# A change to a kernel

A Trainium2 kernel in Tile. Each change is traced through the code before it is run; then its result is given, and at the end why.

## The inputs

From the reference program:

~~~python
D_MODEL = 1024
BATCH = 1
SEQ = 256
DEPTH = 2
GRID_W = 64
CTX_LEN = 256
EPS = 1e-6
MIX_WIDTH = 1024
GMLP_CHUNK = 128
GMLP_GROUPS = 4
GMLP_GROUP_DIM = 128
GMLP_WIDTH = GMLP_GROUPS * GMLP_GROUP_DIM
HGRN_HEADS = 4
HGRN_EXPAND = 128
HGRN_HEAD_V = 128
HGRN_WIDTH = HGRN_HEADS * HGRN_HEAD_V
EVEN_IN = 2 * GMLP_WIDTH + 5 * HGRN_WIDTH
GDN_HEADS = 4
GDN_HEAD_DIM = 128
GDN_WIDTH = GDN_HEADS * GDN_HEAD_DIM
GDN_CONV = 5
MLA_HEADS = 8
MLA_NOPE = 64
MLA_ROPE = 32
MLA_V = 64
MLA_Q_RANK = 256
MLA_KV_RANK = 128
MLA_WIDTH = MLA_HEADS * MLA_V
MLA_SCALE = (MLA_NOPE + MLA_ROPE) ** -0.5
ODD_IN = 4 * GDN_WIDTH + 4 * GDN_HEADS + MLA_Q_RANK + MLA_KV_RANK + MLA_ROPE
ROPE_THETA = 10000.0
ATTN_BLOCK = 128
SCAN_CHUNK = 64
N_GROUPS = 4
EXPERTS_PER_GROUP = 8
N_EXPERTS = N_GROUPS * EXPERTS_PER_GROUP
TOP_K = 2
EXPERT_FF = 512
MOE_BLOCK = 256
kernel_name = 'hybrid_gmlp_hgrn2_gdn_mla_hmoe_trunk'
~~~

The reference program's inputs, by name, type and shape:

~~~text
x: float32 [1, 256, 1024]
c: float32 [1, 1024]
ctx: float32 [1, 256, 1024]
c_ctx: float32 [1024]
ada_w: float32 [2, 1024, 6144]
ada_b: float32 [2, 6144]
norm_mix_w: float32 [2, 1024]
norm_ffn_w: float32 [2, 1024]
even_w_in: float32 [1, 1024, 3584]
even_w_out: float32 [1, 1024, 1024]
gmlp_norm_w: float32 [1, 512]
gmlp_ws: float32 [1, 4, 128, 128]
gmlp_bs: float32 [1, 4, 128]
hgrn_lb_logits: float32 [2, 3, 512]
hgrn_norm_w: float32 [1, 512]
odd_w_in: float32 [1, 1024, 2480]
odd_w_out: float32 [1, 1024, 1024]
gdn_conv_w: float32 [1, 5, 1536]
gdn_a_log: float32 [1, 2, 4]
gdn_dt_bias: float32 [1, 2, 4]
gdn_norm_w: float32 [1, 128]
mla_q_norm_w: float32 [1, 256]
mla_wq_up: float32 [1, 256, 768]
mla_kv_norm_w: float32 [1, 128]
mla_wkv_up: float32 [1, 128, 1024]
mla_qk_norm_q: float32 [1, 96]
mla_qk_norm_k: float32 [1, 96]
router_group_w: float32 [2, 1024, 4]
router_group_b: float32 [2, 4]
router_expert_w: float32 [2, 1024, 32]
router_expert_b: float32 [2, 32]
moe_w_gate: float32 [2, 32, 1024, 512]
moe_w_up: float32 [2, 32, 1024, 512]
moe_w_down: float32 [2, 32, 512, 1024]
~~~

## The kernel

This version passes the check below. Parts that the changes do not touch are left out, as marked.

~~~python
from contextlib import ExitStack
import numpy as np
import concourse.bass as bass
import concourse.tile as tile
from concourse import mybir
from concourse.bass import ds
import concourse._compat as _compat
def _warn_once_fixed(msg, *args, **kwargs):
    kwargs.pop("level", None)
    pass
_compat.warn_once_per_call_stack = _warn_once_fixed
_compat.log.warn_once_per_call_stack = _warn_once_fixed
try:
    import concourse.bass as _b
    _b.log.warn_once_per_call_stack = _warn_once_fixed
except Exception:
    pass
F32 = mybir.dt.float32
F32R = mybir.dt.float32r
BF = mybir.dt.bfloat16
F16 = mybir.dt.float16
I32 = mybir.dt.int32
U8 = mybir.dt.uint8
AF = mybir.ActivationFunctionType
OP = mybir.AluOpType
AX = mybir.AxisListType
PSUM = bass.MemoryType.PSUM
D = 1024
NE = 32
FF = 512
CAP = 64
# ... lines 32 to 38 stand in the diff
    return ap.bitcast(F32)
class Trunk:
    def __init__(self, tc, ins, out, nw=12):
        self.tc = tc
        self.nc = tc.nc
        self.ins = ins
        self.out = out
        self.nw = nw
        self.lo_eng = [tc.nc.vector]
        self.n = 0
    def uid(self, s):
        self.n += 1
        return f"{s}{self.n}"
    def consts(self, pool):
        nc = self.nc
        it = pool.tile([128, 128], F32, name="c_it")
        nc.gpsimd.iota(it, pattern=[[1, 128]], base=0, channel_multiplier=-1,
                       allow_small_or_imprecise_dtypes=True)
        self.ident = pool.tile([128, 128], F32, name="c_ident")
        nc.vector.tensor_scalar(self.ident, it, 0.0, None, op0=OP.is_equal)
        self.iota = it
        self.tri_bf = pool.tile([128, 128], BF, name="c_tri")
        nc.vector.tensor_scalar(self.tri_bf, it, 0.0, None, op0=OP.is_gt)
        self.ones_bf = pool.tile([128, 128], BF, name="c_ones")
        nc.vector.memset(self.ones_bf, 1.0)
        self.slotrow = pool.tile([128, GRP, CAP], F32, name="c_srow")
        nc.gpsimd.iota(self.slotrow, pattern=[[0, GRP], [1, CAP]], base=1, channel_multiplier=0,
                       allow_small_or_imprecise_dtypes=True)
        self.slotp = pool.tile([128, 1], F32, name="c_slotp")
        for h in range(2):
            nc.gpsimd.iota(self.slotp[64 * h:64 * h + 64], pattern=[[0, 1]], base=1, channel_multiplier=1,
                           allow_small_or_imprecise_dtypes=True)
        self.eps = pool.tile([128, 1], F32, name="c_eps")
        nc.vector.memset(self.eps, 1e-6)
        self.desc = pool.tile([128, 8], F32, name="c_desc")
        nc.gpsimd.iota(self.desc, pattern=[[-1, 8]], base=8, channel_multiplier=0,
                       allow_small_or_imprecise_dtypes=True)
        self.tie = pool.tile([128, 8, 8], F32, name="c_tie")
        nc.vector.memset(self.tie, 0.0)
        for e in range(1, 8):
            nc.vector.memset(self.tie[:, e, 0:e], 1.0)
        self.erow = pool.tile([128, 32], F32, name="c_erow")
        nc.gpsimd.iota(self.erow, pattern=[[1, 32]], base=0, channel_multiplier=0,
                       allow_small_or_imprecise_dtypes=True)
    def wload(self, src, shape):
        w = self.wpool.tile([128, 2048], F32, name="w")
        v = w
        if len(shape) == 3:
            v = w[:, 0:shape[1] * shape[2]].rearrange("p (a b) -> p a b", a=shape[1])
        self.nc.sync.dma_start(v, src)
        return v
    def split(self, src):
        nc = self.nc
        hi = self.whpool.tile([128, 1024], F32R, name="wh", bufs=2)
        n = src.shape[1] * src.shape[2]
        lo = self.whpool.tile([128, 1024], F32R, name="wl", bufs=2)
        hv, lv = [x[:, 0:n].rearrange("p (a b) -> p a b", a=src.shape[1]) for x in (hi, lo)]
        nc.scalar.activation(hv, src, AF.Copy)
        self.lo_eng[0].tensor_tensor(lv, src, f32(hv), op=OP.subtract)
        self.lo_eng = self.lo_eng[1:] + self.lo_eng[:1]
        return hv, lv
    def mm3(self, ps, a, b, start, stop):
        mm = self.nc.tensor.matmul
        mm(ps, a[0], b[0], start=start, stop=False)
        mm(ps, a[0], b[1], start=False, stop=False)
        mm(ps, a[1], b[0], start=False, stop=stop)
    def eload(self, src, shape):
        n = len(self.epools)
        p, name = self.epools[self.ecount % n]
        self.ecount += 1
        w = p.tile([128, 2048], F32, name=name)
        self.nc.sync.dma_start(w.rearrange("p (a b) -> p a b", a=shape[1]), src)
        return w.rearrange("p (a b) -> p a b", a=shape[1])
    def expert_loads(self, l, es):
        out = [([], [], []) for e in es]
        def loads():
            for e, (G, U, W) in zip(es, out):
                g = self.ins["moe_w_gate"][l, e].rearrange("(p c) f -> p c f", c=8)
                u = self.ins["moe_w_up"][l, e].rearrange("(p c) f -> p c f", c=8)
                for h in range(2):
# ... lines 119 to 130 left out
        for _ in loads:
            pass
        return out
    def route_tile(self, t, before, lg, ohg, rank, selb, pr, pool):
        nc = self.nc
        g4, e32 = lg[:, t, 0:4], lg[:, t, 4:36].rearrange("p (g e) -> p g e", g=4)
        mg = pool.tile([128, 1], F32, name="r_mg", bufs=2)
        nc.vector.tensor_reduce(mg, g4, axis=AX.X, op=OP.max)
        a = e32[:, :, :, None].to_broadcast([128, 4, 8, 8])
        b = e32[:, :, None, :].to_broadcast([128, 4, 8, 8])
        gt = pool.tile([128, 4, 8, 8], F32, name="r_gt", bufs=2)
        eq = pool.tile([128, 4, 8, 8], F32, name="r_eq", bufs=2)
        nc.vector.tensor_tensor(eq, b, a, op=OP.is_equal)
        sg = pool.tile([128, 4], F32, name="r_sg", bufs=2)
        nc.vector.scalar_tensor_tensor(sg, g4, mg, self.desc[:, 4:8], op0=OP.is_equal, op1=OP.mult)
        nc.vector.tensor_tensor(gt, b, a, op=OP.is_gt)
        rg = pool.tile([128, 1], F32, name="r_rg", bufs=2)
        nc.vector.tensor_reduce(rg, sg, axis=AX.X, op=OP.max)
        nc.vector.tensor_tensor(eq, eq, self.tie[:, None].to_broadcast([128, 4, 8, 8]), op=OP.mult)
        nc.vector.tensor_scalar(ohg[:, t], sg, rg, None, op0=OP.is_equal)
        nc.vector.tensor_add(gt, gt, eq)
        nc.vector.tensor_reduce(rank[:, t], gt, axis=AX.X, op=OP.add)
        nc.vector.scalar_tensor_tensor(selb[:, t].rearrange("p (g e) -> p g e", g=4), rank[:, t], 1.5,
                                       ohg[:, t, :, None].to_broadcast([128, 4, 8]), op0=OP.is_lt, op1=OP.mult)
        for i, tt in enumerate(before):
            nc.tensor.matmul(pr[:, 32 * t:32 * t + 32], self.ones_bf, selb[:, tt], start=(i == 0), stop=False)
        nc.tensor.matmul(pr[:, 32 * t:32 * t + 32], self.tri_bf, selb[:, t], start=not before, stop=True)
    def route_end(self, NT, lg, ohg, rank, selb, pr, keep, pool, psum):
        nc = self.nc
        pos, whl, counts, posT = keep
        cnt = pr[:, 256:288]
        for t in range(NT):
            nc.tensor.matmul(cnt, self.ones_bf, selb[:, t], start=(t == 0), stop=(t == NT - 1))
        nc.vector.scalar_tensor_tensor(pos, pr[:, 0:NT * 32].rearrange("p (t e) -> p t e", t=NT), 1.0, selb, op0=OP.add,
                                       op1=OP.mult)
        nc.vector.tensor_copy(counts, cnt)
        ptp = psum.tile([128, 512], F32, name="mx", bufs=2)
        for t in range(NT):
            nc.tensor.transpose(ptp[0:32, t * 128:(t + 1) * 128], pos[:, t], self.ident)
        nc.scalar.activation(posT, ptp[0:32, 0:NT * 128], AF.Copy)
    def route_weights(self, NT, lg, ohg, rank, whl, pool):
        nc = self.nc
        sh = [128, NT, 4, 8]
        e32 = lg[:, :, 4:36].rearrange("p t (g e) -> p t g e", g=4)
        oh, m, w = [], [], []
        for k in range(2):
            o = pool.tile(sh, F32, name=f"r_oh{k}")
            for t in range(NT):
                nc.vector.scalar_tensor_tensor(o[:, t], rank[:, t], float(k), ohg[:, t, :, None].to_broadcast([128, 4, 8]),
                                               op0=OP.is_equal, op1=OP.mult)
            v = pool.tile(sh, F32, name=f"r_v{k}")
            nc.vector.tensor_tensor(v, o, e32, op=OP.mult)
            x = pool.tile([128, NT], F32, name=f"r_m{k}")
            nc.vector.tensor_reduce(x, v.rearrange("p t g e -> p t (g e)"), axis=AX.X, op=OP.add)
            oh.append(o)
            m.append(x)
        g4 = lg[:, :, 0:4]
        mg = pool.tile([128, NT], F32, name="r_mgw")
        nc.vector.tensor_reduce(mg, g4, axis=AX.X, op=OP.max)
        eg = pool.tile([128, NT, 4], F32, name="r_eg")
        nc.vector.tensor_tensor(eg, g4, mg[:, :, None].to_broadcast([128, NT, 4]), op=OP.subtract)
        nc.scalar.activation(eg, eg, AF.Exp)
        d = pool.tile([128, NT], F32, name="r_d")
        nc.vector.tensor_sub(d, m[1], m[0])
        nc.scalar.activation(d, d, AF.Exp)
        pg = pool.tile([128, NT], F32, name="r_pg")
        nc.vector.tensor_reduce(pg, eg, axis=AX.X, op=OP.add)
        nc.vector.scalar_tensor_tensor(pg, d, 1.0, pg, op0=OP.add, op1=OP.mult)
        nc.vector.reciprocal(pg, pg)
        w2 = pool.tile([128, NT], F32, name="r_w2")
        nc.vector.tensor_mul(w2, pg, d)
        wt = pool.tile(sh, F32, name="r_wt")
        wt2 = pool.tile(sh, F32, name="r_wt2")
        nc.vector.tensor_tensor(wt, oh[0], pg[:, :, None, None].to_broadcast(sh), op=OP.mult)
        nc.vector.tensor_tensor(wt2, oh[1], w2[:, :, None, None].to_broadcast(sh), op=OP.mult)
        nc.vector.tensor_add(wt, wt, wt2)
        wt = wt.rearrange("p t g e -> p t (g e)")
        nc.vector.tensor_copy(whl[:, :, 0:32], wt)
        nc.vector.tensor_tensor(whl[:, :, 32:64], wt, f32(whl[:, :, 0:32]), op=OP.subtract)
    def gather(self, NT, h2h, h2l, whl, gt, ne):
# ... lines 211 to 217 stand in the diff
                c = 2 * c2 + k
                i = 0
                for t in range(NT):
                    for src in (h2h, h2l):
                        nc.tensor.matmul(ps[:, k, :N], src[:, t, c, :], gt[t], start=(i == 0),
                                         stop=(i == 2 * NT - 1))
                        i += 1
            if self.slot_mods is None:
                nc.scalar.activation(xT[:, 2 * c2:2 * c2 + 2, :], ps[:, :, :N], AF.Copy)
            else:
                A, B = self.slot_mods
                for k in range(2):
                    c = 2 * c2 + k
                    nc.vector.tensor_scalar(xT[:, c], ps[:, k, :N], A[:, 0, c:c + 1], B[:, 0, c:c + 1], op0=OP.mult, op1=OP.add)
        pw = self.mps.tile([128, 512], F32, name="mx", bufs=1)
        for t in range(NT):
            nc.tensor.matmul(pw[0:R, :N], whl[:, t, :], gt[t], start=(t == 0), stop=(t == NT - 1))
        wrow = self.mp.tile([64, GRP * CAP], F32, name="wrow", bufs=2)[0:R, :N]
        nc.scalar.activation(wrow, pw[0:R, :N], AF.Copy)
        return xT, wrow
    def slot_weights(self, wrow, slots, M, cols):
        nc = self.nc
        R = wrow.shape[0]
        ptw = self.mps.tile([128, 512], F32, name="mx", bufs=1)
        nc.tensor.transpose(ptw[:M, 0:R], wrow[:, slots:slots + M], self.ident[0:R, 0:R])
        ws = self.mp.tile([128, 1], F32, name="ws", bufs=2)
        wl = self.mp.tile([128, 64], F32, name="wl", bufs=2)
        nc.vector.tensor_copy(wl[:M, 0:R], ptw[:M, 0:R])
        for j, (a, b) in enumerate(cols):
            r = slice(64 * j, 64 * j + 64)
            nc.vector.tensor_add(ws[r], wl[r, a:a + 1], wl[r, b:b + 1])
        return ws
    def experts(self, pair_w, xT, slots, ws, posbc, NT, x_sb, mx5):
        nc = self.nc
        ne = len(pair_w)
        M = ne * CAP
        T = NT * 128
        S = self.mp.tile([128, 512], F32R, name="S", bufs=2)
        nc.vector.tensor_scalar(S[:M, :T], posbc, self.slotp[:M], None, op0=OP.is_equal)
        a = self.mp.tile([128, 512], F32, name="a", bufs=2)
        for j, (G, U, W) in enumerate(pair_w):
            gu = self.mps.tile([128, 512], F32, name="gu", bufs=2)
            g, u = gu[64 * j:64 * j + 64], gu[64 - 64 * j:128 - 64 * j]
            xs = xT[:, :, slots + j * CAP:slots + (j + 1) * CAP]
            for c in range(8):
                nc.tensor.matmul(g, xs[:, c, :], G[c // 4][:, c % 4, :], start=(c == 0), stop=(c == 7))
                nc.tensor.matmul(u, xs[:, c, :], U[c // 4][:, c % 4, :], start=(c == 0), stop=(c == 7))
            sg = self.mp.tile([128, 512], F32, name="sg", bufs=1)
            nc.scalar.activation(sg[64 * j:64 * j + 64], g, AF.Silu)
            nc.vector.tensor_mul(a[64 * j:64 * j + 64], sg[64 * j:64 * j + 64], u)
        pt = self.mps.tile([128, 512], F32, name="mx", bufs=1)
        for c in range(4):
            nc.tensor.transpose(pt[:, c * M:(c + 1) * M], a[:M, c * 128:(c + 1) * 128], self.ident[:M, :M])
        aT = self.mp.tile([128, 4, M], F32, name="aT", bufs=2)
        nc.vector.tensor_copy(aT, pt[:, :4 * M].rearrange("p (c m) -> p c m", c=4))
        ys = []
        for h in range(2):
            y = self.mps.tile([128, 512], F32, name="y", bufs=2)
            for c in range(4):
                for j, (G, U, W) in enumerate(pair_w):
                    nc.tensor.matmul(y[64 * j:64 * j + 64], aT[:, c, 64 * j:64 * j + 64],
                                     W[c // 2][:, c % 2, 512 * h:512 * h + 512], start=(c == 0), stop=(c == 3))
            yh = self.mp.tile([128, 512], F32R, name=f"yh{h}", bufs=1)
            yl = self.mp.tile([128, 512], F32R, name=f"yl{h}", bufs=1)
            nc.scalar.activation(yh[:M], y[:M], AF.Copy, scale=ws[:M])
            nc.vector.scalar_tensor_tensor(yl[:M], y[:M], ws[:M], f32(yh[:M]), op0=OP.mult, op1=OP.subtract)
            ys.append((yh, yl))
        for t in range(NT):
            s = S[:M, t * 128:(t + 1) * 128]
            for h, (yh, yl) in enumerate(ys):
                p = self.mps.tile([128, 512], F32, name="sc", bufs=2)
                nc.tensor.matmul(p, s, yh[:M], start=True, stop=False)
                nc.tensor.matmul(p, s, yl[:M], start=False, stop=True)
                tm = self.mp.tile([128, 512], F32, name="tm", bufs=2)
                nc.vector.tensor_mul(tm, p, mx5[t // 2][:, 512 * h:512 * h + 512])
                xv = x_sb[:, t, 512 * h:512 * h + 512]
                (nc.gpsimd if h else nc.vector).tensor_add(xv, xv, tm)
    def moe_weights(self, l):
        self.W, self.seq = {}, []
        for e in range(0, NE, 2):
            (self.W[e], self.W[e + 1]), loads = self.expert_loads(l, [e, e + 1])
            self.seq.append(loads)
        self.ahead = (x for loads in self.seq for x in loads)
        for _ in range(len(self.epools)):
            next(self.ahead)
    def moe(self, l, NT, h2h, h2l, pos, whl, ov, first, posT, x_sb, mx5, early):
        nc, tc = self.nc, self.tc
        T = NT * 128
        W, seq = self.W, self.seq
        for g in range(NE // GRP):
            gt = []
            for t in range(NT):
                x = self.mp.tile([128, GRP, CAP], F32R, name="gt", bufs=4)
                nc.vector.tensor_tensor(x, self.slotrow, pos[:, t, g * GRP:(g + 1) * GRP, None]
                                        .to_broadcast([128, GRP, CAP]), op=OP.is_equal)
                gt.append(x.rearrange("p a b -> p (a b)"))
            xT, wrow = self.gather(NT, h2h, h2l, whl, gt, GRP)
            if g == 0:
                if first:
                    ei = self.mp.tile([128, 1], I32, name="ov_e0")
                    px = self.mp.tile([128, NT], F32, name="ov_p0")
                    wx = self.mp.tile([128, NT, 2], F32, name="ov_w0")
                    self.overflow_block(0, NT, ov[0], self.running_sum(ov[0], self.mp), pos, whl, self.mp, (ei, px, wx))
                for p, loads in enumerate(seq):
                    for _ in loads:
                        pass
                    if first and p == 2:
                        e = nc.sync.value_load(ei[0:1, 0:1], min_val=0, max_val=31)
                        WX, = self.load_experts(l, [e])
            for p in range(GRP // 2):
                e = g * GRP + 2 * p
                pb = self.mps.tile([128, 512], F32, name="mx", bufs=1)
                sr = self.mp.tile([32, 2, CAP], F32R, name="sr", bufs=2)
                nc.gpsimd.tensor_copy(sr, self.ident[0:32, e:e + 2, None].to_broadcast([32, 2, CAP]))
                nc.tensor.matmul(pb[:, :T], sr.rearrange("p a b -> p (a b)"), posT, start=True, stop=True)
                ws = self.slot_weights(wrow, 2 * p * CAP, 2 * CAP, [(e, 32 + e), (e + 1, 33 + e)])
                self.experts([W[e], W[e + 1]], xT, 2 * p * CAP, ws, pb[:, :T], NT, x_sb, mx5)
                if first and e == 4:
                    self.extra_block(WX, px, wx, NT, h2h, h2l, x_sb, mx5)
        early()
        self.epools = self.epools[NW:]
        self.ecount = 0
        self.overflow(l, NT, h2h, h2l, pos, whl, ov, first, x_sb, mx5)
    def overflow_list(self, NT, counts, pool):
        nc = self.nc
        KB = NT * 128 // CAP
        thr = pool.tile([128, KB], F32, name="ov_thr")
        nc.gpsimd.iota(thr, pattern=[[CAP, KB]], base=CAP, channel_multiplier=0, allow_small_or_imprecise_dtypes=True)
        cmp = pool.tile([128, 32, KB], F32, name="ov_cmp")
        nc.vector.tensor_tensor(cmp, counts[:, :, None].to_broadcast([128, 32, KB]),
                                thr[:, None, :].to_broadcast([128, 32, KB]), op=OP.is_gt)
        ext = pool.tile([128, 32], F32, name="ov_ext")
        nc.vector.tensor_reduce(ext, cmp, axis=AX.X, op=OP.add)
        tot = pool.tile([128, 1], F32, name="ov_tot")
        nc.vector.tensor_reduce(tot, ext, axis=AX.X, op=OP.add)
        nxi = pool.tile([128, 1], I32, name="ov_nxi")
        nc.vector.tensor_copy(nxi, tot)
        return ext, nxi
    def running_sum(self, ext, pool):
        nc = self.nc
        cum = ext
        for s in (1, 2, 4, 8, 16):
            c2 = pool.tile([128, 32], F32, name="ov_cum2", bufs=2)
            nc.vector.tensor_copy(c2[:, 0:s], cum[:, 0:s])
            nc.vector.tensor_add(c2[:, s:], cum[:, s:], cum[:, :32 - s])
            cum = c2
        return cum
    def overflow_block(self, i, NT, ext, cum, pos, whl, pool, out):
        nc = self.nc
        oh = pool.tile([128, 32], F32, name="ov_oh", bufs=2)
        be = pool.tile([128, 2], F32, name="ov_be", bufs=2)
        jk = pool.tile([128, NT, 32], F32, name="ov_jk", bufs=2)
        ei, px, wx = out
        nc.vector.tensor_scalar(oh, cum, float(i), None, op0=OP.is_le)
        nc.vector.tensor_reduce(be[:, 0:1], oh, axis=AX.X, op=OP.add)
        nc.vector.tensor_mul(oh, oh, ext)
        nc.vector.tensor_reduce(be[:, 1:2], oh, axis=AX.X, op=OP.add)
        nc.vector.tensor_scalar(be[:, 1:2], be[:, 1:2], -float(CAP), float(CAP * (i + 1)), op0=OP.mult, op1=OP.add)
# ... lines 376 to 384 left out
    def extra_block(self, W, px, wx, NT, h2h, h2l, x_sb, mx5):
        nc, mp = self.nc, self.mp
        T = NT * 128
        w2 = mp.tile([128, NT, 2], F32R, name="ov_w2")
        nc.vector.tensor_copy(w2, wx)
        gt = []
        pb = self.mps.tile([128, 512], F32, name="mx", bufs=1)
        for t in range(NT):
            x = mp.tile([128, GRP, CAP], F32R, name="gt", bufs=4)
# ... lines 394 to 396 left out
        S = mp.tile([128, 512], F32, name="ov_S")
        nc.scalar.activation(S[0:64, :T], pb[0:64, :T], AF.Copy)
        xT, wrow = self.gather(NT, h2h, h2l, w2, gt, 1)
        ws = self.slot_weights(wrow, 0, CAP, [(0, 1)])
        self.experts([W], xT, 0, ws, S[0:64, :T], NT, x_sb, mx5)
    def overflow(self, l, NT, h2h, h2l, pos, whl, ov, first, x_sb, mx5):
        nc, tc, mp = self.nc, self.tc, self.mp
        ext, nxi = ov
        MAXB = 2 * NT * 128 // CAP
        n_blk = nc.values_load(nxi[0:1, 0:1], min_val=0, max_val=MAXB)
        with tc.If(n_blk > first):
            cum = self.running_sum(ext, mp)
            ei = mp.tile([128, MAXB], I32, name="ov_ei")
            px = mp.tile([128, NT, MAXB], F32, name="ov_px")
            wx = mp.tile([128, NT, 2, MAXB], F32, name="ov_wx")
            for i in range(first, MAXB):
                self.overflow_block(i, NT, ext, cum, pos, whl, mp, (ei[:, i:i + 1], px[:, :, i], wx[:, :, :, i]))
            with tc.For_i(first, n_blk, 1) as i:
                e = nc.sync.value_load(ei[0:1, ds(i, 1)], min_val=0, max_val=31)
                W, = self.load_experts(l, [e])
                pc = mp.tile([128, NT], F32, name="ov_pc")
                nc.vector.tensor_copy(pc, px[:, :, ds(i, 1)].rearrange("p t o -> p (t o)"))
                wc = mp.tile([128, NT, 2], F32, name="ov_wc")
# ... lines 420 to 567 left out
    def hgrn_consts(self, pool, mpool, stage, mask):
        nc = self.nc
        self.M, self.Ml, self.C, self.Cl = [], [], [], []
# ... lines 571 to 573 left out
        for d in range(2):
# ... lines 575 to 578 left out
            self.M.append(m)
# ... lines 580 to 614 left out
    def proj_blocks(self, hT, W, tiles, acc, n=512, fill=None, pre=()):
# ... lines 616 to 667 left out
    def hgrn(self, qT, kk, lfh, lfl, V, sgw, recT, ylast, pool, epool, psum):
# ... lines 669 to 673 left out
        def exps(t, st):
            E = []
            for d in range(2):
                e = epool.tile([128, 4, 2, 128], F32, name=f"E{d}", bufs=2)
                for hp in range(2):
                    ps = psum.tile([128, 2, 256], F32, name="ex", bufs=2)
                    for h in range(2):
                        sl = slice((2 * hp + h) * 128, (2 * hp + h) * 128 + 128)
                        nc.tensor.matmul(ps[:, h], lfh[d][:, t, sl],
                                         self.M[d][:, 2 * st:2 * st + 2].rearrange("p a b -> p (a b)"),
# ... lines 684 to 800 left out
    def even_mixer(self, ada, cat, S, fill, mods):
# ... lines 802 to 804 left out
        with tc.tile_pool(reuse_waits="tile", name="ev", bufs=1) as keep:
# ... lines 806 to 811 left out
            with tc.tile_pool(reuse_waits="tile", name="evh", bufs=1) as hTp, \
                    tc.tile_pool(reuse_waits="tile", name="evps", bufs=1, space=PSUM) as psum, ExitStack() as pst:
# ... lines 814 to 872 left out
            with tc.tile_pool(reuse_waits="tile", name="hg", bufs=1) as pool, tc.tile_pool(reuse_waits="tile", name="hgps", bufs=1, space=PSUM) as psum:
                with tc.tile_pool(reuse_waits="tile", name="hgc", bufs=1) as hc:
                    self.hgrn_consts(hc, pool, S["M"], S["mask"])
# ... lines 876 to 879 left out
    def even_stream(self, key, hh):
        if key == "M":
# ... lines 882 to 890 left out
    def out_proj(self, NT, catT, W, mx2, x_sb, pool, psum, done, late):
        nc = self.nc
        for s in reversed(range(NT // 2)):
# ... lines 894 to 909 left out
            for i in range(2):
                t = 2 * s + i
                for h in range(2):
                    tm = pool.tile([128, 512], F32, name="otm", bufs=2)
                    nc.vector.tensor_mul(tm, ps[i, h], mx2[s][:, 512 * h:512 * h + 512])
                    xv = x_sb[:, t, 512 * h:512 * h + 512]
                    (nc.gpsimd if h else nc.vector).tensor_add(xv, xv, tm)
# ... lines 917 to 935 left out
    def ffn_logits(self, t, x, rwA, cst, lg, pool, psum):
        nc = self.nc
        xT = pool.tile([128, 8, 128], F32, name="xTt", bufs=2)
        xc = x.rearrange("p (k c) -> p c k", c=8)
        for c4 in range(2):
# ... lines 941 to 943 left out
            nc.scalar.activation(xT[:, 4 * c4:4 * c4 + 4], ps, AF.Copy)
# ... lines 945 to 947 left out
        for c in range(8):
            nc.tensor.matmul(pl, xT[:, c], rwA[:, t // 2, c], start=(c == 0), stop=(c == 7))
# ... lines 950 to 989 left out
    def odd_mixer(self, ada, x_sb, x_done, S):
        nc, tc, ins = self.nc, self.tc, self.ins
        NT = 4
        held = ExitStack()
# ... lines 994 to 1015 left out
        with tc.tile_pool(reuse_waits="tile", name="odx", bufs=1) as xp:
# ... lines 1017 to 1121 left out
        with tc.tile_pool(reuse_waits="tile", name="gd2", bufs=1, side="right") as p2, tc.tile_pool(reuse_waits="tile", name="mla", bufs=1) as mp, \
                tc.tile_pool(reuse_waits="tile", name="gdps", bufs=1, space=PSUM) as psum:
            mqT = mp.tile([96, 8, 256], F32, name="mqT")
            mkT = mp.tile([96, 8, 512], F32, name="mkT")
            vv = mp.tile([128, NT, 8, 64], F32, name="mvv")
            with tc.tile_pool(reuse_waits="tile", name="mla1", bufs=1) as p1:
# ... lines 1128 to 1133 left out
            with tc.tile_pool(reuse_waits="tile", name="mla2", bufs=1) as p1:
# ... lines 1135 to 1235 left out
        S = [None, None]
# ... lines 1237 to 1345 left out
                pt = psum.tile([128, 4, 128], F32, name="at", bufs=2)
# ... lines 1347 to 1353 left out
                ps = psum.tile([128, 512], F32, name="at", bufs=2)
# ... lines 1355 to 1363 left out
                ps = psum.tile([128, 4, 128], F32, name="at", bufs=2)
# ... lines 1365 to 1375 left out
            po = psum.tile([128, 256], F32, name="at", bufs=2)
# ... lines 1377 to 1381 left out
                    ps = psum.tile([128, 512], F32, name="at", bufs=2)
# ... lines 1383 to 1392 left out
                    pt = psum.tile([128, 4, 128], F32, name="at", bufs=2)
# ... lines 1394 to 1412 left out
def hgrn_tables():
    i = np.arange(128)
    M = np.zeros((128, 2, 8, 128), np.float32)
    mask = np.zeros((128, 8, 128), np.float32)
    t = i[:, None]
    for k, s in enumerate((0, 64, 32, 16, 8, 4, 2, 1)):
        if s == 0:
            M[:, 0, k] = t <= i
            M[:, 1, k] = t >= i
# ... lines 1422 to 1424 left out
        M[:, 0, k] = (t >= np.minimum(i + 1, mid)) & (t <= np.maximum(i, mid - 1))
        M[:, 1, k] = (t >= np.minimum(i, mid)) & (t <= np.maximum(i - 1, mid - 1))
        x = t ^ i
        mask[:, k] = (x >= s) & (x < 2 * s)
    return M.reshape(128, 2048), mask
def build(tc, ins, out):
# ... lines 1431 to 1443 left out
    S = {}
# ... lines 1445 to 1449 left out
    held = ExitStack()
# ... lines 1451 to 1463 left out
        S[key] = []
# ... lines 1465 to 1467 left out
    S["M"] = K.even_stream("M", 0)
# ... lines 1469 to 1472 left out
    with tc.tile_pool(reuse_waits="tile", name="adps", bufs=1, space=PSUM) as aps:
# ... lines 1474 to 1491 left out
    for l in range(2):
# ... lines 1493 to 1512 left out
        with tc.tile_pool(reuse_waits="tile", name="po", bufs=1) as pp, tc.tile_pool(reuse_waits="tile", name="pops", bufs=1, space=PSUM) as pps:
# ... lines 1514 to 1539 left out
            with tc.tile_pool(reuse_waits="tile", name="ow", bufs=2, side="right") as K.whpool:
# ... lines 1541 to 1551 left out
        if NZ[l]:
            wz = wst.enter_context(tc.tile_pool(reuse_waits="tile", name="wz", bufs=NZ[l], side="right"))
            K.epools = K.epools + [(wz, "wz")] * NZ[l]
            for i in range(NZ[l]):
                K.ecount = NW + NX[l] + i
                next(K.ahead)
        with tc.tile_pool(reuse_waits="tile", name="mo", bufs=1) as K.mp, \
                tc.tile_pool(reuse_waits="tile", name="mops", bufs=1, space=PSUM) as K.mps:
            K.slot_mods = K.ffc[1] if l else None
            ov = K.overflow_list(NT, counts, K.mp)
# ... lines 1562 to 1597 left out
~~~

## The check

Each version is built for the chip and then run in the instruction-level simulator with its race detector on. The run must end, and the outputs must be finite and agree with the reference within bounds. A version can fail by a data race, a semaphore race, a deadlock, NaN or inf, wrong values, a read of memory that it has not written, or a refusal by the build. The simulator fills memory that was never written with NaN and refuses most reads of bytes that still belong to an earlier tile. Tile gives a tile its slot at its first write; tiles of one tag take their slots in the order in which the code first writes them, while other ready work may be reordered; a deadlock over slots is found when the kernel is built.

## Change 1, to the kernel above

~~~diff
--- before.py
+++ after.py
@@ -32,7 +32,7 @@
 GRP = 4
 NW = 5
 NX = (5, 9)
-NZ = (0, 0)
+NZ = (1, 1)
 ADA_STEPS = 2
 ADA_C = (8, 0, 1, 2, 3, 4, 5, 6, 7)
 def f32(ap):
@@ -211,7 +211,7 @@
         nc = self.nc
         N = ne * CAP
         R = whl.shape[2]
-        xT = self.mp.tile([128, 8, GRP * CAP], F32, name="xT", bufs=2)[:, :, :N]
+        xT = self.mp.tile([128, 8, GRP * CAP], F32, name="xT", bufs=1)[:, :, :N]
         for c2 in range(4):
             ps = self.mps.tile([128, 512], F32, name="xg", bufs=1).rearrange("p (k n) -> p k n", k=2)
             for k in range(2):
~~~

### Trace

1. The diff, hunk by hunk.
 - `NZ = (0, 0)` becomes `(1, 1)`: in both layers `if NZ[l]:` now runs; it opens pool "wz" (SBUF, side "right", `bufs=NZ[l]` = 1, tag "wz"), appends one entry to `K.epools`, sets `K.ecount` and pulls one more load from `K.ahead`.
 - `xT` in `gather`: tag "xT" of pool "mo" goes from 2 slots to 1; shape [128, 8, 256] F32.

2. Space. One "w" tile is [128, 2048] F32 = 8192 bytes per partition. One "xT" slot is 8·256·4 = 8192 bytes per partition. Pool "mo" shrinks by 8192, pool "wz" adds 8192. While both are open the sum is unchanged. "wz" is opened just before "mo"; whether anything else is live between the two openings that is closed by "mo" time cannot be seen, but the adjacent lines show none: `with tc.tile_pool(... name="mo" ...)` follows at once. The size trade is exact. Side "right" against other right-side pools: "ow" is closed by its `with` before this point, if the block's indentation is as printed.

3. Is the epool index consistent? `eload` computes `self.epools[self.ecount % n]` with n the current length. With NW = 5 and NX = (5, 9), before the block n is presumably NW + NX[l] = 10 or 14, since the code uses `K.ecount = NW + NX[l] + i`. After appending, n = 11 or 15. For l = 0: `K.ecount = 10`, 10 % 11 = 10, the new entry; `ecount` becomes 11, and the following load takes 11 % 11 = 0. For l = 1: 14 % 15 = 14, then 15 % 15 = 0. The rotation continues at the oldest slot, as it should.

4. How many loads preceded? `moe_weights` does `for _ in range(len(self.epools)): next(self.ahead)`. If it is called with 10 pools, ten loads are done; the eleventh goes to wz. Whether it is called when n is NW only, and extended similarly for NX, is in left-out lines; the constant `NW + NX[l]` fits either. Slot i holds load i, and each reuse waits for the matmuls of the earlier tile.

5. Does each `next` do exactly one `eload`? The body is left out; the loop over `_ in range(len(self.epools))` gives one yield per pool, so one load per yield is consistent.

6. Deadlock over the weight slots: in `moe`, at g == 0, `for p, loads in enumerate(seq): for _ in loads: pass` exhausts all loads before the experts are written. Per expert pair there are 2 × (2 + 2 + 2) = 12 loads by G[c // 4], U[c // 4], W[c // 2]. `eload` writes wait on earlier slots' readers that the code issues later. All loads are on `nc.sync`; they wait on PE readers. With 11 slots the thirteenth load waits for load 2's readers, which lie in the first pair. Does the first pair need a load behind a blocked one? For pair 0, load 11 (of 0 to 11) reuses slot 0, released after expert 0's gate matmuls, if gate loads come first. The matmuls of expert j=0 need G, U only, then j=1. This held at 10 slots in layer 0; 11 is weaker pressure.

7. The extra block with `first`: at p == 2, `value_load` then `load_experts(l, [e])` places 6 loads after pair 2's, consumed after `e == 4`. Load order equals use order. The count modulo 11 or 15 does not alter this; different tags "w…" and "wz" rotate singly. Each has one slot per entry if entries are per slot.

8. End of `moe`: `self.epools = self.epools[NW:]`, `self.ecount = 0`, then `overflow` loads with the rest: 6 entries for l = 0, 10 for l = 1. `load_experts(l, [e])` issues six loads. With 6 entries including wz, each expert's tiles have their own slot. The pool wz must still be open then: `wst.enter_context` is on a stack whose close is left out. The same stack appears to serve this purpose.

9. Now xT with one slot. Writers: `gather`, four `c2` copies. Readers: `experts` matmuls of the same group. Group g+1's `gather` is written after both pairs of g, so the slot's release needs only earlier code. But the extra block: `if first and e == 4` lies in the loop over p with g = 1, p = 0 (e = 4 = 1·4 + 0). At that point group 1's xT is still to be read by p = 1 (e = 6).

10. Does that close a cycle? `extra_block` calls `self.gather(NT, h2h, h2l, w2, gt, 1)`, which allocates the same tag "xT" and first writes it there. With one slot, that write waits for release of group 1's xT. The release depends on all accessors, among them `self.experts([W[6], W[7]], xT, ...)`, whose matmuls come later in code. Are those matmuls free to be issued ahead? They use PSUM tags "gu", "mx", with slots first written in code order: "mx" (`bufs=1`) for pair e=6's `pb` comes after the extra block's "mx" tiles `pw`, `ptw`, `pt`. The "gu" tile of e = 6 is first written after the extra expert's "gu", whose matmul needs the extra xT.

11. So the extra xT waits for the e = 6 matmuls, and those wait their turn in tag "gu" behind the extra expert's `gu`, which reads the extra xT. With two slots, as before, the extra xT took the second. The cycle exists wherever `first` is true; some layer passing first=1 is in left-out lines, yet the extra code and `range(first, MAXB)` exist for it.

12. Forecast: steps 9 to 11 give a slot cycle on every schedule, found at build, ahead of any run-time effect. Space is the other doubt, and it balances.

Verdict before the run: it deadlocks (chance of passing: 5 in 100).

### Result

The version deadlocked.

~~~text
DeadlockException: Deadlock detected!
Tile sr_5014 (needed by I-5015, InstTensorCopy from kernel.py::331) is waiting for a slot of tag 'sr' (without tag= or offset=, a tile's tag is its name) of pool 'mo' (bufs=2); all of that tag's slots are held by sr_4656, sr_4879.
Tile gt_4790 (needed by I-4791, InstTensorTensor from kernel.py::311) is waiting for a slot of tag 'gt' (without tag= or offset=, a tile's tag is its name) of pool 'mo' (bufs=4); all of that tag's slots are held by gt_4459, gt_4462, gt_4465, gt_4468.
Tile wx_3665 (needed by I-3666, InstDMACopy from kernel.py::110) is waiting for a slot of tag 'wx' (without tag= or offset=, a tile's tag is its name) of pool 'wx' (bufs=5); all of that tag's slots are held by wx_3643, wx_3645, wx_3647, wx_3649, wx_3651.
Tile xg_4492 (needed by I-4493, InstMatmult from kernel.py::222) is waiting for a slot of tag 'xg' (without tag= or offset=, a tile's tag is its name) of pool 'mops' (bufs=1); all of that tag's slots are held by xg_4474.
Tile xT_4473 (needed by I-4491, InstActivation from kernel.py::226) is waiting for a slot of tag 'xT' (without tag= or offset=, a tile's tag is its name) of pool 'mo' (bufs=1); all of that tag's slots are held by xT_4241.
Tile wz_3675 (needed by I-3676, InstDMACopy from kernel.py::110) is waiting for a slot of tag 'wz' (without tag= or offset=, a tile's tag is its name) of pool 'wz' (bufs=1); all of that tag's slots are held by wz_3653.
Tile w_3661 (needed by I-3662, InstDMACopy from kernel.py::110) is waiting for a slot of tag 'w' (without tag= or offset=, a tile's tag is its name) of pool 'w' (bufs=5); all of that tag's slots are held by w_3639, w_3641, w_3655, w_3657, w_3659.
If the tiles on a line above must be live at the same time, raise bufs= for their tag or give some of them another tag.
  line 1594, in kernel: with tile.TileContext(nc, schedule_with_timeline_sim=True) as tc:
~~~

## Trying a fix

Steps 9 to 11 found it. xT_4473 is the extra block's gather, after gt_4459 to gt_4468; xT_4241 is group 1's, still due at e = 6. The other lines queue behind that. The extra tile needs another slot: its 8·64·4 = 2048 bytes fit tag "a", which has two.

~~~diff
--- before.py
+++ after.py
@@ -212,5 +212,5 @@
         N = ne * CAP
         R = whl.shape[2]
-        xT = self.mp.tile([128, 8, GRP * CAP], F32, name="xT", bufs=1)[:, :, :N]
+        xT = self.mp.tile([128, 8, N], F32, name="xT" if ne == GRP else "a", bufs=1 if ne == GRP else 2)
         for c2 in range(4):
             ps = self.mps.tile([128, 512], F32, name="xg", bufs=1).rearrange("p (k n) -> p k n", k=2)
~~~

Group 1 keeps its single "xT" slot while the extra block uses "a". The extra expert's own activation takes the second "a" slot, and the gathered tile is released after the gate and up matmuls, all before e = 6 writes "a", so no cycle remains there. Tag "a" stays at 2048 bytes per slot, so the space trade is unchanged. The doubts are the left-out overflow code and the lifetime of pool "wz". Chance of passing: 84 in 100.

The patched version passed the check.

The run confirms that a slot outside tag "xT" breaks the cycle, and that pool "wz" fits and the left-out code builds; the patched version was not run on a chip. The patch removes the slot cycle and keeps both parts of the change: `NZ = (1, 1)`, and one slot for tag "xT".

## Why change 1 failed

The deciding rule is the check's stated one: a tag's tiles are first written in code order, so readers of the outer `xT` that write a later "gu" tile cannot go ahead of the extra expert's "gu" tile, whose matmuls read the nested gather's tile. Before the change, `name="xT", bufs=2` gave that gather a slot of its own beside group 1's tile.

On a chip. The build stops while the instructions are being ordered, so no program exists and nothing reaches a chip.

On a chip. The build stops while the instructions are being ordered, so no program exists and nothing reaches a chip.

The trace in hindsight. The forecast was right, by the right cause; steps 9 to 11 decided it. One count in step 9 holds for one branch only: "four `c2` copies" is right where `slot_mods` is None; in layer 1 `K.ffc[1] if l` selects the other branch, with two `tensor_scalar` writes per `c2`, eight in all. The failing write, an InstActivation, is of the first branch. Step 10 names "mx" beside "gu", but the matmuls that read `xT` write "gu" tiles only, so "gu" is the tag that closes the cycle it describes. Steps 3 to 8 rested partly on left-out lines. The message confirms pools of 5, 5 and 1 slots, which fits layer 0; that `first` is true for the failing call follows from the cycle and the tile ids, as the message does not state it. The patched version keeps "wz" and one "xT" slot at the same space total and passes, which settles the space and rotation doubts for the check.

To carry over. When a tag's `bufs` is cut, look for a nested call that takes a tile of that tag while an outer tile of it still has readers later in the code, and check whether those readers must wait for the nested work, through the slots of another tag or through data.
